# A change to a kernel

A Trainium2 kernel in raw Bass. Each change is traced through the code before it is run; then its result is given, and at the end why.

## The inputs

From the reference program:

~~~python
D_MODEL = 1024
BATCH = 1
SEQ = 256
DEPTH = 2
N_MEM = 256
D_MIX = D_MODEL
CONV_HEADS = 4
CONV_DIM = D_MIX // 4
CONV_WIDTH = 3
REC_HEADS = 4
REC_DIM = D_MIX // 2
REC_HEAD_DIM = REC_DIM // REC_HEADS
REC_EXPAND = 128
REC_FDIM = REC_HEADS * REC_EXPAND
CHUNK = 64
POOL_DIM = D_MIX - CONV_DIM - REC_DIM
POOL_WINDOWS = (2, 4, 8, 16)
POOL_GROUP = POOL_DIM // len(POOL_WINDOWS)
D_IN = 3 * CONV_DIM + 2 * REC_FDIM + 2 * REC_DIM + POOL_DIM
CA_HEADS = 4
CA_HEAD_DIM = D_MODEL // CA_HEADS
D_FF = 2816
ALPHA = (2.0 * DEPTH) ** 0.25
BETA = (8.0 * DEPTH) ** -0.25
LN_EPS = 1e-5
RMS_EPS = 1e-6
DEPTH_2 = 1
PLE_DIM = 256
LRU_WIDTH = D_MODEL
LRU_BLOCKS = 8
LRU_BLOCK = LRU_WIDTH // LRU_BLOCKS
CONV_WIDTH_2 = 4
LRU_C = 8.0
LRU_A_MIN = 0.9
LRU_A_MAX = 0.999
GLA_HEADS = 4
GLA_DK = D_MODEL // 2 // GLA_HEADS
GLA_DV = D_MODEL // GLA_HEADS
GLA_RANK = 16
GLA_TAU = 16.0
GLA_CHUNK = 64
N_EXPERTS = 32
TOP_K = 4
D_FF_2 = D_MODEL
SWIGLU_LIMIT = 7.0
SWIGLU_ALPHA = 1.702
def setup_inputs(seed=0):
    out = dict(first_inputs(seed))
    for name, value in second_inputs(seed + 1).items():
        if name != "x":
            out[name + "_2"] = value
    return out
def setup_inputs(seed=0):
    import zlib
    import numpy as np
    out = dict(_drawn_inputs(seed))
    spreads = {}
    factors = {'rec_norm_g': 4.74,
     'pool_scale': 3.691,
     'ln2_g_2': 8.66,
     'ln2_b_2': 8.146,
     'w_ple_gate_2': 23.656,
     'b_ple_gate_2': 200.0,
     'p_2': 5.97,
     'w_ple_2': 5.932}
    for name, (base, spread) in spreads.items():
        noise = np.random.default_rng([zlib.crc32(name.encode()), seed]).standard_normal(out[name].shape)
        drawn = base * np.exp(spread * noise) if base else spread * noise
        out[name] = __import__('jax').numpy.asarray(drawn.astype(out[name].dtype))
    for name, factor in factors.items():
        out[name] = (out[name] * factor).astype(out[name].dtype)
    return out
~~~

## The kernel

This version passes the check below. Parts that the changes do not touch are left out, as marked.

~~~python
from contextlib import ExitStack, contextmanager
import numpy as np
import concourse.bass as bass
from concourse import mybir
F32 = mybir.dt.float32
F32R = mybir.dt.float32r
U8 = mybir.dt.uint8
ALU = mybir.AluOpType
ACT = mybir.ActivationFunctionType
AX = mybir.AxisListType
P = 128
T = 256
TT = T // P
D = 1024
DT = D // P
LAYERS = 2
FF = 2816
CH = 256
NCH = FF // CH
RING = 12
SLOT = 2048
ALPHA = (2.0 * LAYERS) ** 0.25
ALPHA2 = 2.0 ** 0.25
# ... lines 24 to 29 left out
CAP = 64
# ... lines 31 to 41 left out
WORK = 20804
HDH, HDL, MEMH = Q, PR, MEMT
WH, XH, XL, ML = 6, 9, 10, 11
LNP = {0: KT, 1: PR, 2: KT, 3: IG, "A": IG, "B": IG}
BDOWN, BUPROWS, ROUTER, BEFORE = 5120, TH + 1024, 20000, 20256
EXTRA = (1024, Y, XC, IG, V, R)
CELLS = (6, 7, 8, 9, 10, 11, 0, 1, 12, 13, 2, 3, 4, 5, 14, 15, 16, 17)
TURN = len(CELLS) // 6
TURNS = (EXPERTS - 2) // TURN
# ... lines 51 to 56 stand in the diff
        self.old_place, self.old_per = None, None
        self.slots = {}
        self.iters = {}
    def turn(self):
        self.old_place, self.old_per = self.place, self.per
        self.place, self.per = {}, {}
class Line:
    def __init__(self, book, sem, key, unit=1):
        self.book, self.sem, self.key, self.unit = book, sem, key, unit
        self.n, self.loops = 0, []
    def add(self, name):
        self.n += 1
        assert (self.key, name) not in self.book.place, (self.key, name)
        self.book.place[self.key, name] = (self.n, tuple(self.loops))
        return self.sem
    def at(self, name, plus=0, **iters):
        if self.book.old_place is None:
            return 1
        n, loops = self.book.old_place[self.key, name]
        v = plus + n
        for loop in loops:
            per = self.book.old_per[self.key, loop]
            it = iters[loop] if loop in iters else self.book.iters[loop]
            if per and not (isinstance(it, int) and it == 0):
                v = v + it * per
        return v * self.unit
@contextmanager
def counted(book, eng, name, n, lines, also=None):
    start = [ln.n for ln in lines]
    for ln in lines:
# ... lines 87 to 93 left out
    for ln, s in zip(lines, start):
        ln.loops.pop()
        ln.book.per[ln.key, name] = ln.n - s
        ln.n = s + (ln.n - s) * n
class Fork:
    def __init__(self, book, eng, name, lines):
        self.book, self.eng, self.name, self.lines = book, eng, name, lines
        self.start = [ln.n for ln in lines]
        self.most = list(self.start)
    def end(self, branch, offset):
        for i, ln in enumerate(self.lines):
            self.book.place[ln.key, (self.name, branch)] = (ln.n, ())
            if self.book.old_place is not None:
                ends = [self.book.old_place[ln.key, (self.name, b)][0] for b in ("few", "many")]
                if max(ends) > ln.n:
                    if ln.n > self.start[i]:
# ... lines 110 to 115 stand in the diff
        self.book.place[ln.key, mark + (branch,)] = (ln.n, ())
        if self.book.old_place is not None:
            most = max(self.book.old_place[ln.key, mark + (b,)][0] for b in ("few", "many"))
            if most > ln.n:
                self.eng.wait_ge(ln.sem, ln.n)
                self.eng.sem_inc(ln.sem, most - ln.n)
                ln.n = most
    def join(self, name=None):
        for ln, n in zip(self.lines, self.most):
            ln.n = n
            if name:
                self.book.place[ln.key, name] = (n, ())
# ... lines 128 to 144 left out
def program(nc, book, a):
    book.iters = {}
    with ExitStack() as ctx:
        def sb(name, shape, dt=F32):
            return ctx.enter_context(nc.sbuf_tensor(name, shape, dt))
        def line(name, unit=1):
            return Line(book, ctx.enter_context(nc.semaphore(name)), name, unit)
        with nc.sbuf_tensor("ring", [P, RING, SLOT], F32) as ring, nc.sbuf_tensor("work", [P, WORK], F32) as work:
            pass
        ring_halves = [sb(f"ring_halves{i}", [P, SLOT], F32R) for i in range(RING)]
        work_halves, at = {}, 0
# ... lines 156 to 162 left out
        hn = sb("hn", [P, TT, D])
        hT = sb("hT", [P, DT, T])
        ident = sb("ident", [P, P])
        ones = sb("ones", [P, P])
# ... lines 167 to 172 left out
        stat = sb("stat", [P, TT, 2, 6])
        mv = sb("mv", [P, TT, 2])
        rstd = sb("rstd", [P, TT])
        small = sb("small", [P, 64])
# ... lines 177 to 179 left out
        epsc = sb("epsc", [P, 3])
# ... lines 181 to 183 left out
        ps = ctx.enter_context(nc.psum_tensor("ps", [P, 8, 512], F32))
        loaded = [line(f"loaded{s}", 16) for s in range(RING + len(EXTRA))]
        used = [line(f"used{s}") for s in range(RING + len(EXTRA))]
        emptied = [line(f"emptied{b}") for b in range(8)]
        pe_full = line("pe_full")
        act_done = line("act_done")
        dve_done = line("dve_done")
# ... lines 191 to 194 left out
        h_ready = line("h_ready")
# ... lines 196 to 201 left out
        out_done = line("out_done", 16)
        passed = ctx.enter_context(nc.semaphore("passed"))
        slot_of = book.slots
        order = split_order()
        place_of = {name: n for n, name in enumerate(order)}
        def w(off, size, shape=None, **kw):
            v = work[:, off:off + size]
            return v.rearrange(shape, **kw) if shape else v
# ... lines 210 to 233 left out
        def t_bank(tag, t):
            first = 4 + 2 * t if tag[0] == "B" else 2 * t if tag[0] != 1 else 2 - 2 * t
            return first
        def col(name, i, n=1):
            if name in COLS_EVEN_ODD:
                at = 16 + 8 * (i % 2) + COLS_EVEN_ODD[name] + i // 2
                return cols[:, 2, at:at + 1]
            for b, group in enumerate((COLS1, COLS2, COLS3)):
                at = 0
                for nm, rows in group:
                    if nm == name:
                        return cols[:, b, at + i:at + i + n]
                    at += rows
# ... lines 247 to 254 left out
        def before_ln(tag):
            n, L = tag if len(tag) == 2 else (tag[0], 0)
            return {0: ("x",) if L == 0 else (3, L - 1), 1: (0, L), 2: (1, L), 3: (2, L), "A": (3, LAYERS - 1),
                    "B": ("A",)}[n]
        def cell(s):
            return ring[:, s, :] if s < RING else w(EXTRA[s - RING], SLOT)
# ... lines 261 to 266 stand in the diff
        def plain(eng):
            eng.sem_inc(passed, 1)
        block = ctx.enter_context(nc.Block())
        @block.sync
        def _(sp):
            xin = a["x"].rearrange("a (t p) n -> p (a t) n", p=P)
            sp.dma_start(ident[:], a["c_ident"]).then_inc(x_in[0].add("ident"), 16)
            for t in range(TT):
                sp.dma_start(h[:, t, :], xin[:, t, :]).then_inc(x_in[t].add("x"), 16)
            pos, size = [0], [WH]
            def load(name, src, shape, part=P, **kw):
# ... lines 278 to 288 left out
                sp.wait_ge(used[s].sem, used[s].at(name))
                sp.dma_start(dst, src).then_inc(loaded[s].sem, 16)
            def load_pair(name, second, src):
# ... lines 292 to 295 left out
                for x, i in ((name, s), (second, s2)):
                    used[i].add(x)
                    slot_of[x] = i
                    sp.wait_ge(used[i].sem, used[i].at(x))
                    plain(sp)
                if s < RING:
                    sp.dma_start(ring[:, s:s + 2, :].rearrange("p s n -> p (s n)"), src).then_inc(loaded[s].sem, 16)
# ... lines 303 to 305 left out
                elif s == RING + 2:
                    sp.wait_ge(h_ready.sem, h_ready.at(("h", ("A",))))
                    sp.wait_ge(dve_done.sem, dve_done.at("rows"))
                else:
                    sp.wait_ge(pe_full.sem, pe_full.at(("ple", 1, 1)))
                    sp.wait_ge(dve_done.sem, dve_done.at(("y", "g", 3)))
                lo, step = EXTRA[s - RING], EXTRA[s2 - RING] - EXTRA[s - RING]
                dst = w(lo, 2 * step, "p (s n) -> p s n", s=2)[:, :, 0:SLOT]
                sp.dma_start(dst, src.rearrange("p (s n) -> p s n", s=2)).then_inc(loaded[s].sem, 16)
# ... lines 315 to 318 left out
            def ln_params(tag, g, b, i=0):
                at = LNP[tag[0]]
                sp.wait_ge(h_ready.sem, h_ready.at(("h", before_ln(tag))))
# ... lines 322 to 324 left out
            def params():
                sp.dma_start(cnt[:], a["c_cnt"]).then_inc(prm.add("cnt"), 16)
                sp.dma_start(brout[:], a["b_router_2"]).then_inc(prm.add("brout"), 16)
                def row(name, b, at):
# ... lines 329 to 331 left out
                    sp.dma_start(work[at:at + v.shape[0], Y + b * P:Y + b * P + P], v)\
                        .then_inc(prm.add(("row", name)), 16)
# ... lines 334 to 338 left out
                for nm, at in COLS_EVEN_ODD.items():
                    sp.dma_start(work[at:at + 4, Y + 384:Y + 640], a[nm].rearrange("a (k n) -> (a k) n", n=CH))\
                        .then_inc(prm.add(("row", nm)), 16)
# ... lines 342 to 345 left out
                for L in range(LAYERS):
                    for g in range(4):
                        lo = 64 * (g % 2)
# ... lines 349 to 351 left out
            def ffn(tag, wg, wu, wd):
# ... lines 353 to 356 left out
                def gate(c):
                    load((tag, "gate", c), g[:, L, :, c * CH:c * CH + CH], "p (k n) -> p k n", k=DT)
# ... lines 359 to 440 left out
            sp.wait_ge(dve_done.sem, dve_done.at("scan"))
# ... lines 442 to 445 left out
            sp.dma_start(w(BEFORE, 256), a["c_moe"].rearrange("p a n -> p (a n)")).then_inc(tables.add("before"), 16)
# ... lines 447 to 455 left out
            sp.wait_ge(pe_full.sem, pe_full.at(("O", "g", 3)))
# ... lines 457 to 467 left out
            sp.wait_ge(dve_done.sem, dve_done.at(("y", "g", 3)))
# ... lines 469 to 478 left out
            for j in range(4):
                load(f"pg{j}", rows(wpg, 2 * j), "p (k n) -> p k n", k=2)
            s = pos[0] % RING
            used[s].add("last norm")
            slot_of["last norm"] = s
            sp.wait_ge(used[s].sem, used[s].at("last norm"))
            for i, x in enumerate(("ln2_g_2", "ln2_b_2")):
# ... lines 486 to 497 stand in the diff
                pe.sem_inc(used[s].sem, 1)
            for b in range(8):
                pe.sem_inc(emptied[b].sem, 1)
            def open_bank(b, name):
                emptied[b].add(name)
                pe.wait_ge(emptied[b].sem, emptied[b].at(name))
            def evacuated(b, name):
                pe.wait_ge(emptied[b].sem, emptied[b].at(name, 1))
            def arrived(name, plus=0):
                s = slot_of[name]
                pe.wait_ge(loaded[s].sem, loaded[s].at(name, plus))
                return s
            def release(mm, name):
                mm.then_inc(used[slot_of[name]].sem, 1)
            def full(mm, name):
                mm.then_inc(pe_full.add(name), 1)
# ... lines 514 to 546 left out
            def strip(tag, k):
                return bass.ds(CH * (k // 2) + k % 2, P, step=2) if tag[0] == "A" else slice(k * P, k * P + P)
            def transposes(tag, t, src):
                b = t_bank(tag, t)
                open_bank(b, ("T", tag, t))
                open_bank(b + 1, ("T", tag, t))
                for k in range(DT):
                    if tag != ("x",) and k == 0:
                        pe.wait_ge(dve_done.sem, dve_done.at(("hn half", tag, t)))
                    if tag != ("x",) and k == 4:
                        normed(tag, t)
                    mm = pe.transpose(ps[:, b + k // 4, (k % 4) * P:(k % 4) * P + P], src[:, t, strip(tag, k)],
                                      ident[:])
                full(mm, ("T", tag, t))
            def normed(tag, t):
                pe.wait_ge(dve_done.sem, dve_done.at(("hn", tag, t)))
            def turned_copied(tag, t):
                for b in range(2):
                    evacuated(t_bank(tag, t) + b, ("T", tag, t))
# ... lines 566 to 662 left out
            def level(tag, lv):
# ... lines 664 to 699 left out
            def mix(L):
# ... lines 701 to 716 left out
                for j in range(2):
# ... lines 718 to 720 left out
                    for t in range(TT):
                        if j == 0:
                            open_bank(4 + t, ("ri", L))
                        for k in range(4):
                            tok = slice(t * P, t * P + P)
# ... lines 726 to 990 left out
            def whole_rows(name, lhs, is_first, is_last, here=False):
# ... lines 992 to 998 left out
                mm.then_inc(used[s].sem, 1)
            def gather(name):
                open_bank(2, name)
                for k in range(DT):
                    for t in range(TT):
                        mm = pe.matmul(ps[:, 2, k * CAP:k * CAP + CAP], h[:, t, strip(("A",), k)],
                                       work[:, GS + t * CAP:GS + t * CAP + CAP], start=(t == 0), stop=(t == TT - 1))
                mm.then_inc(pe_full.add(name), 1)
            def combine(name):
                for t in range(TT):
                    for half in range(2):
                        lo = half * CAP
# ... lines 1011 to 1018 stand in the diff
                def gate_up(ph):
                    for x in range(2):
                        open_bank(x, (ph, "gu", x))
                    copied = (ph, "GT") if ph == TAIL[-1] else (ph, "xg")
                    pe.wait_ge(emptied[2].sem, emptied[2].at(copied))
                    for k in range(DT):
                        name = weight(ph, "u", k)
                        s = arrived(name) if k % 2 == 0 else slot_of[name]
                        for x in range(2):
                            for lo, c0 in ((0, 0), (CAP, D)):
                                mm = pe.matmul(ps[lo:lo + CAP, x, :],
                                               work[:, XG + k * CAP:XG + k * CAP + CAP],
                                               cell(s)[:, c0 + 512 * x:c0 + 512 * x + 512],
                                               start=(k == 0), stop=(k == DT - 1))
# ... lines 1033 to 1038 stand in the diff
                    for f in range(4):
                        mm = pe.transpose(ps[:, x, f * P:f * P + P],
                                          gut[:, bass.ds(512 * x + f, P, step=4)], ident[:])
                    full(mm, (ph, "gut", x))
                def gates_turned(ph):
                    open_bank(2, (ph, "GT"))
                    if ph == TAIL[-1]:
                        pe.wait_ge(dve_done.sem, dve_done.at("last gates"))
# ... lines 1047 to 1049 left out
                def down(ph):
                    open_bank(3, (ph, "y"))
                    for j in range(4):
# ... lines 1053 to 1056 left out
                        for kk in range(2):
                            f = 2 * j + kk
                            for half in range(2):
                                mm = pe.matmul(ps[half * CAP:half * CAP + CAP, 3, :],
                                               work[:, ACTS + f * CAP:ACTS + f * CAP + CAP],
                                               cell(s)[:, kk * D + half * 512:kk * D + half * 512 + 512],
                                               start=(f == 0), stop=(f == DT - 1))
                        mm.then_inc(used[s].sem, 1)
                def expert(ph):
                    gate_up(ph)
# ... lines 1067 to 1075 stand in the diff
                    for i in range(TURN):
# ... lines 1077 to 1085 stand in the diff
                        open_bank(bank, (ph, "all", what, j))
                        for pt in range(2):
                            o = c0 + 512 * (j // 2) + 2 * (j % 2) + pt
                            for k in range(DT):
                                s = slot_of[weight(ph, "u", k)]
# ... lines 1091 to 1094 left out
                                if (j, what, pt) == (3, "u", 1):
                                    mm.then_inc(used[s].sem, 1)
# ... lines 1097 to 1111 left out
                    down(ph, 2)
                    down(ph, 3)
                with counted(book, pe, "many", TURNS, emptied + [pe_full], "e"):
                    for i in range(TURN):
# ... lines 1116 to 1136 stand in the diff
            gather("xg0")
            expert_biases()
            pe.wait_ge(dve_done.sem, dve_done.at("most"))
            lines = emptied + [pe_full]
            fork = Fork(book, pe, "experts", lines)
# ... lines 1142 to 1179 stand in the diff
                ins.then_inc(act_done.add(name), 1)
            def mine(name):
                act.wait_ge(act_done.sem, act_done.at(name))
            def copy_out(bank, dst, src=None):
                nc.scalar.copy(dst, ps[:, bank, :] if src is None else src).then_inc(emptied[bank].sem, 1)
            def pe_group(name):
                act.wait_ge(pe_full.sem, pe_full.at(name))
            def bank_empty(b, name):
                act.wait_ge(emptied[b].sem, emptied[b].at(name, 1))
            def high(name):
                s = slot_of[name]
                act.wait_ge(loaded[s].sem, loaded[s].at(name))
                nc.scalar.copy(high_of(name)[:], ring[:, s, :]).then_inc(hi_done.add(name), 1)
# ... lines 1193 to 1197 left out
            def evac_T(tag, t, gname=None, i=None):
                pe_group(("T", tag, t))
                b = t_bank(tag, t)
                tok = slice(t * P, t * P + P)
                if gname is None:
                    copy_out(b, hT[:, 0:4, tok], ps[:, b, :].rearrange("p (k t) -> p k t", k=4))
                    return
                for k in range(4):
                    ins = nc.scalar.activation(hT[:, k, tok], ps[:, b, k * P:k * P + P], ACT.Identity,
                                               bias=col(gname[1], i + k), scale=col(gname[0], i + k))
                ins.then_inc(emptied[b].sem, 1)
            def x_high(tag, t):
# ... lines 1210 to 1212 left out
                tok = slice(t * P, t * P + P)
                done(nc.scalar.copy(xh[:, :, tok], hT[:, :, tok]), ("xhigh", tag, t))
            def root_table():
                nc.scalar.activation(small[:, 61:62], epsc[:, 0:1], ACT.Sqrt)
# ... lines 1217 to 1219 left out
            def ln(tag, gname, i, between=None):
                parts = tail_of(tag)
                for t in range(TT):
                    if t == 1 and between:
                        between()
                    act.wait_ge(dve_done.sem, dve_done.at(("var", tag, t)))
# ... lines 1226 to 1287 left out
            def roots(names, n, eps, bank=0):
                for j, name in enumerate(names):
                    pe_group(name)
                    nc.scalar.activation(work[:, Q + 512 * j:Q + 512 * j + 512], ps[:, bank + j, :], ACT.Sqrt,
                                         bias=epsc[:, eps:eps + 1], scale=1.0 / n).then_inc(emptied[bank + j].sem, 1)
# ... lines 1293 to 1358 left out
            def cross_attention(L):
# ... lines 1360 to 1362 left out
                def expo(hd):
                    b = hd % 2
                    act.wait_ge(dve_done.sem, dve_done.at(("nm", hd, L)))
                    for t in range(TT):
                        ins = nc.scalar.activation(work[:, FQ + 512 * b + t * T:FQ + 512 * b + t * T + T],
                                                   ps[:, b, t * T:t * T + T], ACT.Exp, bias=smax[:, hd, t:t + 1],
                                                   scale=1.0 / 16, accum_out=ssum[:, hd, t:t + 1])
                        if t == 1:
                            ins.then_inc(emptied[b].sem, 1)
                def turned(hd, bank):
# ... lines 1373 to 1458 left out
            for hd in range(HEADS):
# ... lines 1460 to 1463 left out
                ins = nc.scalar.activation(pr[:, hd, :], ps[:, 2 + hd // 2, (hd % 2) * T:(hd % 2) * T + T], ACT.Abs,
                                           bias=col("gla_b_gate_2", hd))
# ... lines 1466 to 1493 left out
            for j in range(4):
# ... lines 1495 to 1499 left out
                nc.scalar.activation(work[:, TH + 512 * (j % 2):TH + 512 * (j % 2) + 512], ps[:, j % 2, :],
                                     ACT.Sigmoid).then_inc(emptied[j % 2].sem, 1)
# ... lines 1502 to 1522 left out
            for t in range(TT):
                act.wait_ge(dve_done.sem, dve_done.at(("rmax", t)))
                done(nc.scalar.activation(work[:, GATES + t * 32:GATES + t * 32 + 32],
                                          work[:, LOGIT + t * 32:LOGIT + t * 32 + 32], ACT.Exp,
                                          bias=small[:, 40 + t:41 + t]), ("rexp", t))
# ... lines 1528 to 1540 left out
            copy_out(2, w(XG, 512))
            def few():
                def expert(ph):
                    pe_group((ph, "gu", 0))
                    copy_out(0, gut[:, 0:512])
                    slot_used(act, weight(ph, "u", DT - 1))
# ... lines 1547 to 1557 stand in the diff
                    copy_out(3, w(YS, 512))
                with counted(book, act, "few", TURNS, [act_done], "e"):
                    for i in range(TURN):
                        expert(i)
                for i in TAIL:
                    expert(i)
            def many():
                def expert(ph):
                    for j in range(4):
                        act.wait_ge(emptied[2 * (j % 2)].sem, emptied[2 * (j % 2)].at((ph, "all", "g", j), 1))
                        done(nc.scalar.activation(w(SG, 512), w(GH, 512), ACT.Sigmoid, scale=SIG_ALPHA), (ph, "sg", j))
                with counted(book, act, "many", TURNS, [act_done], "e"):
                    for i in range(TURN):
# ... lines 1571 to 1605 stand in the diff
            links = [0]
            def done(ins, name):
                ins.then_inc(dve_done.add(name), 1)
            def link(ins):
                links[0] += 1
                name = ("link", links[0])
                ins.then_inc(dve_done.add(name), 1)
                dve.wait_ge(dve_done.sem, dve_done.at(name))
            def mine(name):
                dve.wait_ge(dve_done.sem, dve_done.at(name))
            def pe_group(name):
                dve.wait_ge(pe_full.sem, pe_full.at(name))
            def act_event(name):
                dve.wait_ge(act_done.sem, act_done.at(name))
            def bank_empty(b, name, **iters):
                dve.wait_ge(emptied[b].sem, emptied[b].at(name, 1, **iters))
# ... lines 1622 to 1630 left out
            def evac_T(tag, t, gname=None, i=None):
                pe_group(("T", tag, t))
                b = t_bank(tag, t) + 1
                tok = slice(t * P, t * P + P)
                if gname is None:
                    v.tensor_copy(hT[:, 4:8, tok], ps[:, b, :].rearrange("p (k t) -> p k t", k=4))\
                        .then_inc(emptied[b].sem, 1)
                    return
                for k in range(4):
                    ins = v.tensor_scalar(hT[:, 4 + k, tok], ps[:, b, k * P:k * P + P], col(gname[0], i + 4 + k),
                                          col(gname[1], i + 4 + k), ALU.mult, ALU.add)
                ins.then_inc(emptied[b].sem, 1)
            def x_low(tag, t):
                tok = slice(t * P, t * P + P)
# ... lines 1645 to 1658 left out
            def ln(tag, gname, i, alpha, between=None):
                parts = tail_of(tag)
                dve.wait_ge(h_ready.sem, h_ready.at(("h", before_ln(tag))))
# ... lines 1662 to 1776 left out
            def mix(L):
# ... lines 1778 to 1818 left out
                def gated(j):
                    bank_empty(j, ("ms", "r", j, L))
                    link(v.reciprocal(work[:, Q + 512 * j:Q + 512 * j + 512], work[:, Q + 512 * j:Q + 512 * j + 512]))
                    for uu in range(2):
                        u = 2 * j + uu
                        ins = v.scalar_tensor_tensor(out=work[:, FQ + u * T:FQ + u * T + T],
                                                     in0=ps[:, obank("r", j), uu * T:uu * T + T],
                                                     scalar=col("rec_norm_g", L * 4 + u),
                                                     in1=work[:, Q + u * T:Q + u * T + T], op0=ALU.mult, op1=ALU.mult)
                    ins.then_inc(emptied[obank("r", j)].sem, 1)
                    bank_empty(obank("r", j), ("O", r, j))
                    bank_empty(j, (f"rg{j}", L))
                    done(v.tensor_tensor(work[:, Y + 512 + 512 * j:Y + 1024 + 512 * j],
                                         work[:, Y + 512 + 512 * j:Y + 1024 + 512 * j],
                                         work[:, FQ + 512 * j:FQ + 512 * j + 512], ALU.mult), ("y", "r", j, L))
# ... lines 1834 to 2028 left out
            dve.wait_ge(lnp_in.sem, lnp_in.at((("A",), 1)))
            done(v.tensor_tensor(h[:, 1, :], hn[:, 1, :], w(LNP["A"], D), ALU.mult), "scaled")
# ... lines 2031 to 2042 left out
            done(v.tensor_tensor(h[:, 1, :], h[:, 1, :], w(LNP["A"] + D, D), ALU.add), "rows")
# ... lines 2044 to 2065 left out
            def few():
                def expert(ph, e):
                    dve.wait_ge(pe_full.sem, pe_full.at((ph, "gut", 0), -1))
                    for t in range(TT):
                        pos, _, gate = of_expert(e, t)
# ... lines 2071 to 2075 left out
                    for x in range(2):
# ... lines 2077 to 2084 left out
                        v.tensor_tensor(tiles(uh), gu[:, :, CAP:P], bu, ALU.add).then_inc(emptied[x].sem, 1)
# ... lines 2086 to 2088 left out
                        dve.wait_ge(act_done.sem, act_done.at((ph, "sig", x)))
# ... lines 2090 to 2096 left out
            def many():
                pe_group("bd")
                dve.wait_ge(h_ready.sem, h_ready.at(("h", ("A",))))
                mine("rows")
                biases_out()
                def swish(ph, e, j):
# ... lines 2103 to 2123 left out
                    dve.wait_ge(act_done.sem, act_done.at((ph, "sg", j)))
                    done(v.tensor_tensor(work[:, ACTT + 512 * j:ACTT + 512 * j + 512], uh, sg, ALU.mult), (ph, "act", j))
                def expert(ph, e):
# ... lines 2127 to 2135 left out
                    for b in range(4, 8):
                        bank_empty(b, (ph, "moe"))
                with counted(book, dve, "many", TURNS, [dve_done], "e") as e:
                    for i in range(TURN):
# ... lines 2140 to 2200 stand in the diff
            def done(ins, name):
                ins.then_inc(pool_done.add(name), 1)
            def link(ins):
                name = ("link", pool_done.n)
                ins.then_inc(pool_done.add(name), 1)
                pool.wait_ge(pool_done.sem, pool_done.at(name))
            def residual(tag):
# ... lines 2208 to 2211 left out
                for t in range(1 if tag[0] == "A" else TT):
                    pool.wait_ge(dve_done.sem, dve_done.at(("hn", tag, t)))
                    link(g.tensor_tensor(h[:, t, :], hn[:, t, :], w(at, D), ALU.mult))
                    ins = g.tensor_tensor(h[:, t, :], h[:, t, :], w(at + D, D), ALU.add)
                    if t == 1 or tag[0] == "A":
                        ins.then_inc(h_ready.add(("h", tag)), 1)
                pool.wait_ge(h_ready.sem, h_ready.at(("h", tag)))
            pool.wait_ge(x_in[0].sem, x_in[0].at("x"))
            pool.wait_ge(x_in[1].sem, x_in[1].at("x"))
            pool.sem_inc(h_ready.add(("h", ("x",))), 1)
# ... lines 2222 to 2263 left out
LOGIT, CHOSEN, GATES, GT, POS, GS, GG, TOP = 0, 64, 128, 192, 448, 640, 768, 20512
IOTA = BEFORE + P
BUP, GGT, XG, YS, ACTS = 3072, 3584, 4096, 4608, 5120
GH, UH, SG = 6144, 6656, 7168
ACTT, SGB = 3584, 11776
# ... lines 2269 to 2303 left out
~~~

## The check

Each version is built for the chip and then run in the instruction-level simulator with its race detector on. The run must end, and the outputs must be finite and agree with the reference within bounds. A version can fail by a data race, a semaphore race, a deadlock, NaN or inf, wrong values, a read of memory that it has not written, or a refusal by the build. The simulator fills memory that was never written with NaN and refuses most reads of bytes that still belong to an earlier tile.

## Change 1, to the kernel above

~~~diff
--- before.py
+++ after.py
@@ -51,6 +51,7 @@
 TAIL = (TURN, TURN + 1)
 PTOK, PTURN, PLE = AA, AA + 512, TH
 FIRST_PAIR = WH
+PARTS = ((0, 0, 512), (0, 512, 512), (1, 0, 512), (1, 512, 256), (1, 768, 256))
 class Book:
     def __init__(self):
         self.place, self.per = {}, {}
@@ -110,6 +111,9 @@
                         self.eng.wait_ge(ln.sem, ln.n + offset[i])
                     self.eng.sem_inc(ln.sem, max(ends) - ln.n)
             self.most[i] = max(self.most[i], ln.n)
+            ln.n = self.start[i]
+    def close(self):
+        for i, ln in enumerate(self.lines):
             ln.n = self.start[i]
     def level(self, branch, ln):
         mark = (self.name, "level")
@@ -261,6 +265,7 @@
         def weight(i, what, k):
             return ("moe", i, what, k)
         gut = hT[:].rearrange("p k t -> p (k t)")
+        rows_of = gut[:, 1024:1536]
         def slot_used(eng, name, plus=0, **iters):
             s = slot_of[name]
             eng.wait_ge(used[s].sem, used[s].at(name, plus + 1, **iters))
@@ -486,12 +491,10 @@
                 sp.dma_start(ring[:, s, i * D:i * D + D], a[x][0:1, :].to_broadcast([P, D]))\
                     .then_inc(loaded[s].add("last norm" if i else "last norm scale"), 16)
             out = a["out"].rearrange("a (t p) n -> p (a t) n", p=P)
-            for t in range(TT):
-                for half in range(2):
-                    c = slice(half * 512, half * 512 + 512)
-                    sp.wait_ge(dve_done.sem, dve_done.at(("out", t, half)))
-                    sp.dma_start(out[:, t, c], h[:, t, c]).then_inc(out_done.add((t, half)), 16)
-            sp.wait_ge(out_done.sem, 64)
+            for t, lo, n in PARTS:
+                sp.wait_ge(dve_done.sem, dve_done.at(("out", t, lo, "few")))
+                sp.dma_start(out[:, t, lo:lo + n], h[:, t, lo:lo + n]).then_inc(out_done.add((t, lo)), 16)
+            sp.wait_ge(out_done.sem, 16 * len(PARTS))
         @block.tensor
         def _(pe):
             for s in range(RING + len(EXTRA)):
@@ -1011,8 +1014,8 @@
                         mm = pe.matmul(ps[:, 4 + 2 * t + half, :], work[lo:lo + CAP, GGT + t * P:GGT + t * P + P],
                                        work[lo:lo + CAP, YS:YS + 512], start=False, stop=False,
                                        skip_group_check=True)
-                    if name == "end few":
-                        full(mm, (name, t))
+                        if name == "end few":
+                            full(mm, (name, t, half))
                 if name != "end few":
                     full(mm, name)
             def few():
@@ -1033,6 +1036,21 @@
                             if k == DT - 1 and x == 0:
                                 full(mm, (ph, "gu", 0))
                         mm.then_inc(used[s].sem, 1)
+                def gather_rows(ph):
+                    open_bank(2, (ph, "xg"))
+                    for t in range(TT):
+                        for half in range(2):
+                            mm = pe.matmul(ps[half * CAP:half * CAP + CAP, 2, :],
+                                           work[:, GS + t * CAP:GS + t * CAP + CAP],
+                                           h[:, t, half * 512:half * 512 + 512], start=(t == 0), stop=(t == TT - 1))
+                    full(mm, (ph, "xg"))
+                def rows_turned(ph):
+                    evacuated(2, (ph, "xg"))
+                    open_bank(0, (ph, "xgt"))
+                    for b in range(4):
+                        mm = pe.transpose(ps[:, 0, b * P:b * P + P],
+                                          rows_of[:, bass.ds(CH * (b // 2) + b % 2, P, step=2)], ident[:])
+                    full(mm, (ph, "xgt"))
                 def turned(ph, x):
                     pe.wait_ge(emptied[x].sem, emptied[x].at((ph, "gu", x), 1))
                     emptied[x].add((ph, "gut", x))
@@ -1067,9 +1085,11 @@
                     turned(ph, 0)
                     if ph != TAIL[-1]:
                         pe.wait_ge(sel_ready.sem, sel_ready.at((ph, "sel")))
-                        gather((ph, "xg"))
+                        gather_rows(ph)
                     turned(ph, 1)
                     combine((ph, "back"))
+                    if ph != TAIL[-1]:
+                        rows_turned(ph)
                     gates_turned(ph)
                     down(ph)
                 with counted(book, pe, "few", TURNS, emptied + [pe_full], "e"):
@@ -1077,9 +1097,11 @@
                         expert(i)
                 for i in TAIL:
                     expert(i)
+                gate_bias("few", 0)
                 evacuated(3, (TAIL[-1], "y"))
-                fork.level("few", pe_full)
                 combine("end few")
+                for b in (1, 2, 3):
+                    gate_bias("few", b)
             def many():
                 def gate_up(ph, j):
                     for what, bank, c0 in (("g", 2 * (j % 2), 0), ("u", 2 * (j % 2) + 1, D)):
@@ -1116,21 +1138,63 @@
                         expert(i)
                 for i in TAIL:
                     expert(i)
-                fork.level("many", pe_full)
                 for t in range(TT):
                     for half in range(2):
                         b = 4 + 2 * t + half
                         open_bank(b, "summed")
                         mm = pe.matmul(ps[:, b, :], ident[:], hn[:, t, half * 512:half * 512 + 512],
                                        start=True, stop=True)
-                    full(mm, ("end many", t))
-            def gate_biases(branch):
+                        full(mm, ("end many", t, half))
+                for b in range(4):
+                    gate_bias("many", b)
+            def gate_bias(branch, b):
                 row = arrived("bpg")
-                for b in range(4):
-                    open_bank(b, ("pg", branch))
-                    o = 512 * (b % 2)
-                    mm = pe.matmul(ps[:, b, :], ones[0:1, :], ring[0:1, row, o:o + 512], start=True, stop=False)
-                mm.then_inc(used[row].sem, 1)
+                open_bank(b, ("pg", branch))
+                t, lo, n = PARTS[b]
+                mm = pe.matmul(ps[:, b, 0:n], ones[0:1, :], ring[0:1, row, lo:lo + n], start=True, stop=False)
+                if b == 4:
+                    mm.then_inc(used[row].sem, 1)
+            def gate_part(b, j):
+                t, lo, n = PARTS[b]
+                s = slot_of[f"pg{j}"]
+                for kk in range(2):
+                    mm = pe.matmul(ps[:, b, 0:n], hT[:, 2 * j + kk, t * P:t * P + P],
+                                   ring[:, s, kk * D + lo:kk * D + lo + n], start=False,
+                                   stop=(j == 3 and kk == 1))
+                return mm
+            def gate_projection(branch):
+                last = ("B", branch)
+                def last_turn(t):
+                    b = t_bank(last, t)
+                    for x in range(2):
+                        open_bank(b + x, ("T", last, t))
+                        pe.wait_ge(dve_done.sem, dve_done.at(("hn" if x else "hn half", last, t)))
+                        for k in range(4):
+                            mm = pe.transpose(ps[:, b + x, k * P:k * P + P], hn[:, t, strip(last, 4 * x + k)], ident[:])
+                        full(mm, ("T half", last, t, x))
+                def turned_part(t, j):
+                    if j in (0, 2):
+                        line = dve_done if j else act_done
+                        pe.wait_ge(line.sem, line.at(("turned", last, t, j)))
+                    else:
+                        b = t_bank(last, t) + j // 2
+                        evacuated(b, ("T", last, t))
+                last_turn(0)
+                for n, j in enumerate((0, 2, 1, 3)):
+                    turned_part(0, j)
+                    arrived(f"pg{j}")
+                    for half in range(2):
+                        mm = gate_part(half, j)
+                    if n == 1:
+                        last_turn(1)
+                        gate_bias(branch, 4)
+                full(mm, ("pg", 0, branch))
+                for j in range(4):
+                    turned_part(1, j)
+                for b in (2, 3, 4):
+                    for j in range(4):
+                        mm = gate_part(b, j)
+                    full(mm, ("pg", b, branch))
             pe.wait_ge(h_ready.sem, h_ready.at(("h", ("A",))))
             pe.wait_ge(dve_done.sem, dve_done.at("rows"))
             pe.wait_ge(sel_ready.sem, sel_ready.at("sel0"))
@@ -1142,38 +1206,12 @@
             n = pe.value_load(most[0:1, 0:1])
             with pe.If(n < CAP + 1):
                 few()
-                gate_biases("few")
-                fork.end("few", [0] * 9)
+                gate_projection("few")
+                fork.close()
             with pe.Else():
                 many()
-                gate_biases("many")
-                fork.end("many", [0] * 9)
-            fork.join("experts done")
-            last = ("B",)
-            def gate_part(t, half, j):
-                s = slot_of[f"pg{j}"]
-                for kk in range(2):
-                    mm = pe.matmul(ps[:, 2 * t + half, :], hT[:, 2 * j + kk, t * P:t * P + P],
-                                   ring[:, s, kk * D + half * 512:kk * D + half * 512 + 512],
-                                   start=False, stop=(j == 3 and kk == 1))
-                return mm
-            transposes(last, 0, hn)
-            turned_copied(last, 0)
-            for j in range(2):
-                arrived(f"pg{j}")
-                for half in range(2):
-                    gate_part(0, half, j)
-            transposes(last, 1, hn)
-            for j in (2, 3):
-                arrived(f"pg{j}")
-                for half in range(2):
-                    mm = gate_part(0, half, j)
-            full(mm, ("pg", 0))
-            turned_copied(last, 1)
-            for half in range(2):
-                for j in range(4):
-                    mm = gate_part(1, half, j)
-                full(mm, ("pg", 1, half))
+                gate_projection("many")
+                fork.close()
         @block.scalar
         def _(act):
             def done(ins, name):
@@ -1547,11 +1585,15 @@
                     copy_out(1, gut[:, 512:1024])
                     if ph != TAIL[-1]:
                         pe_group((ph, "xg"))
-                        copy_out(2, w(XG, 512))
+                        copy_out(2, rows_of)
                     for x in range(2):
                         act.wait_ge(dve_done.sem, dve_done.at((ph, "gh", x)))
                         done(nc.scalar.activation(w(SG + 256 * x, 256), w(GH + 256 * x, 256), ACT.Sigmoid,
                                                   scale=SIG_ALPHA), (ph, "sig", x))
+                    if ph != TAIL[-1]:
+                        pe_group((ph, "xgt"))
+                        copy_out(0, w(XG, 512, "p (x b c) -> p b x c", x=2, b=4),
+                                 ps[:, 0, :].rearrange("p (b x c) -> p b x c", b=4, x=2))
                     pe_group((ph, "GT"))
                     nc.scalar.copy(w(GGT, 256), ps[:, 2, 0:256]).then_inc(emptied[2].sem, 1)
                     slot_used(act, weight(ph, "d", 3))
@@ -1571,35 +1613,43 @@
                         expert(i)
                 for i in TAIL:
                     expert(i)
+            def gated(branch):
+                last = ("B", branch)
+                def evac_last(t):
+                    pe_group(("T half", last, t, 0))
+                    b = t_bank(last, t)
+                    tok = slice(t * P, t * P + P)
+                    for k in range(4):
+                        ins = nc.scalar.activation(hT[:, k, tok], ps[:, b, k * P:k * P + P], ACT.Identity,
+                                                   bias=col("ln2_b_2", k), scale=col("ln2_g_2", k))
+                        if k == 1:
+                            done(ins, ("turned", last, t, 0))
+                    ins.then_inc(emptied[b].sem, 1)
+                root_table()
+                for t in range(TT):
+                    act.wait_ge(dve_done.sem, dve_done.at(("var", last, t)))
+                    done(nc.scalar.activation(rstd[:, t:t + 1], mv[:, t, 1:2], ACT.Sqrt, bias=epsc[:, 0:1]),
+                         ("std", last, t))
+                    if t == 0:
+                        evac_last(0)
+                evac_last(1)
+                nc.scalar.activation(small[:, 62:63], epsc[:, 0:1], ACT.Sigmoid)
+                for b, (t, lo, n) in enumerate(PARTS):
+                    pe_group(("pg", b if t else 0, branch))
+                    done(nc.scalar.activation(w(SGB + t * D + lo, n), ps[:, b, 0:n], ACT.Sigmoid),
+                         ("gate", t, lo, branch))
             act.wait_ge(dve_done.sem, dve_done.at("most"))
             fork = Fork(book, act, "experts", [act_done])
             n = act.value_load(most[0:1, 0:1])
             with act.If(n < CAP + 1):
                 few()
-                fork.end("few", [0])
+                gated("few")
+                fork.close()
             with act.Else():
                 many()
-                fork.end("many", [0])
-            fork.join()
-            root_table()
-            for t in range(TT):
-                act.wait_ge(dve_done.sem, dve_done.at(("var", ("B",), t)))
-                done(nc.scalar.activation(rstd[:, t:t + 1], mv[:, t, 1:2], ACT.Sqrt, bias=epsc[:, 0:1]),
-                     ("std", ("B",), t))
-                if t == 0:
-                    evac_T(("B",), t, ("ln2_g_2", "ln2_b_2"), 0)
-            evac_T(("B",), 1, ("ln2_g_2", "ln2_b_2"), 0)
-            nc.scalar.activation(small[:, 62:63], epsc[:, 0:1], ACT.Sigmoid)
-            def gate(t, half):
-                b = 2 * t + half
-                nc.scalar.activation(w(SGB + 512 * b, 512), ps[:, b, :], ACT.Sigmoid).then_inc(emptied[b].sem, 1)
-            pe_group(("pg", 0))
-            gate(0, 0)
-            gate(0, 1)
-            for half in range(2):
-                pe_group(("pg", 1, half))
-                gate(1, half)
-            act.wait_ge(out_done.sem, 64)
+                gated("many")
+                fork.close()
+            act.wait_ge(out_done.sem, 16 * len(PARTS))
         @block.vector
         def _(dve):
             v = nc.vector
@@ -2140,61 +2190,74 @@
                         expert(i, e * TURN + i)
                 for i in TAIL:
                     expert(i, TURN * TURNS + i - TURN)
+            def finish(branch):
+                last = ("B", branch)
+                def joined(t, half):
+                    pe_group(("end " + branch, t, half))
+                    c = slice(half * 512, half * 512 + 512)
+                    b = 4 + 2 * t + half
+                    v.scalar_tensor_tensor(out=hn[:, t, c], in0=h[:, t, c], scalar=ALPHA2, in1=ps[:, b, :],
+                                           op0=ALU.mult, op1=ALU.add).then_inc(emptied[b].sem, 1)
+                def statistics(t):
+                    for half in range(2):
+                        b = 4 + 2 * t + half
+                        dve.wait_ge(emptied[b].sem, emptied[b].at(("T", last, t)))
+                        ins = v.bn_stats(stat[:, t, half, :], hn[:, t, half * 512:half * 512 + 512])
+                    link(ins)
+                    done(v.bn_aggr(mv[:, t, :], stat[:, t, :, :].rearrange("p a b -> p (a b)")), ("var", last, t))
+                def apply_rows(t):
+                    act_event(("std", last, t))
+                    link(v.reciprocal(rstd[:, t:t + 1], rstd[:, t:t + 1]))
+                    for half in range(2):
+                        x = hn[:, t, half * 512:half * 512 + 512]
+                        done(v.tensor_scalar(x, x, mv[:, t, 0:1], rstd[:, t:t + 1], ALU.subtract, ALU.mult),
+                             ("hn" if half else "hn half", last, t))
+                def evac_last(t):
+                    pe_group(("T half", last, t, 1))
+                    b = t_bank(last, t) + 1
+                    tok = slice(t * P, t * P + P)
+                    for k in range(4):
+                        ins = v.tensor_scalar(hT[:, 4 + k, tok], ps[:, b, k * P:k * P + P], col("ln2_g_2", 4 + k),
+                                              col("ln2_b_2", 4 + k), ALU.mult, ALU.add)
+                        if k == 1:
+                            done(ins, ("turned", last, t, 2))
+                    ins.then_inc(emptied[b].sem, 1)
+                joined(0, 0)
+                joined(0, 1)
+                statistics(0)
+                joined(1, 0)
+                apply_rows(0)
+                joined(1, 1)
+                evac_last(0)
+                statistics(1)
+                apply_rows(1)
+                evac_last(1)
+                s = slot_of["last norm"]
+                dve.wait_ge(loaded[s].sem, loaded[s].at("last norm"))
+                for t in range(TT):
+                    mine(("hn", last, t))
+                    link(v.tensor_tensor(h[:, t, :], hn[:, t, :], ring[:, s, 0:D], ALU.mult))
+                    done(v.tensor_tensor(h[:, t, :], h[:, t, :], ring[:, s, D:2 * D], ALU.add), ("h", last, t))
+                for t, lo, n in PARTS:
+                    mine(("h", last, t))
+                    act_event(("gate", t, lo, branch))
+                    x = w(SGB + t * D + lo, n)
+                    link(v.tensor_tensor(x, x, w(PLE + t * D + lo, n), ALU.mult))
+                    y = h[:, t, lo:lo + n]
+                    done(v.tensor_tensor(y, y, x, ALU.add), ("out", t, lo, branch))
+            dve.wait_ge(h_ready.sem, h_ready.at(("h", ("A",))))
             fork = Fork(book, dve, "experts", [dve_done])
             n = dve.value_load(most[0:1, 0:1])
             with dve.If(n < CAP + 1):
                 few()
-                fork.end("few", [0])
+                fork.level("few", dve_done)
+                finish("few")
+                fork.close()
             with dve.Else():
                 many()
-                fork.end("many", [0])
-            fork.join()
-            last = ("B",)
-            def joined(t):
-                for half in range(2):
-                    c = slice(half * 512, half * 512 + 512)
-                    v.scalar_tensor_tensor(out=hn[:, t, c], in0=h[:, t, c], scalar=ALPHA2,
-                                           in1=ps[:, 4 + 2 * t + half, :], op0=ALU.mult, op1=ALU.add)\
-                        .then_inc(emptied[4 + 2 * t + half].sem, 1)
-            def statistics(t):
-                for half in range(2):
-                    bank_empty(4 + 2 * t + half, "experts done")
-                    ins = v.bn_stats(stat[:, t, half, :], hn[:, t, half * 512:half * 512 + 512])
-                link(ins)
-                done(v.bn_aggr(mv[:, t, :], stat[:, t, :, :].rearrange("p a b -> p (a b)")), ("var", last, t))
-            def apply_rows(t):
-                act_event(("std", last, t))
-                link(v.reciprocal(rstd[:, t:t + 1], rstd[:, t:t + 1]))
-                for half in range(2):
-                    x = hn[:, t, half * 512:half * 512 + 512]
-                    done(v.tensor_scalar(x, x, mv[:, t, 0:1], rstd[:, t:t + 1], ALU.subtract, ALU.mult),
-                         ("hn", last, t) if half else ("hn half", last, t))
-            dve.wait_ge(h_ready.sem, h_ready.at(("h", ("A",))))
-            pe_group(("end few", 0))
-            joined(0)
-            statistics(0)
-            pe_group(("end few", 1))
-            joined(1)
-            apply_rows(0)
-            statistics(1)
-            evac_T(last, 0, ("ln2_g_2", "ln2_b_2"), 0)
-            apply_rows(1)
-            evac_T(last, 1, ("ln2_g_2", "ln2_b_2"), 0)
-            s = slot_of["last norm"]
-            dve.wait_ge(loaded[s].sem, loaded[s].at("last norm"))
-            for t in range(TT):
-                mine(("hn", last, t))
-                link(v.tensor_tensor(h[:, t, :], hn[:, t, :], ring[:, s, 0:D], ALU.mult))
-                done(v.tensor_tensor(h[:, t, :], h[:, t, :], ring[:, s, D:2 * D], ALU.add), ("h", last, t))
-            for t in range(TT):
-                mine(("h", last, t))
-                for half in range(2):
-                    b = 2 * t + half
-                    bank_empty(b, "experts done")
-                    x = w(SGB + 512 * b, 512)
-                    link(v.tensor_tensor(x, x, w(PLE + 512 * b, 512), ALU.mult))
-                    y = h[:, t, half * 512:half * 512 + 512]
-                    done(v.tensor_tensor(y, y, x, ALU.add), ("out", t, half))
+                fork.level("many", dve_done)
+                finish("many")
+                fork.close()
         @block.gpsimd
         def _(pool):
             g = nc.gpsimd
~~~

### Trace

1. The hunks, in order.
- `PARTS`: five output pieces (t, lo, n); piece b uses PSUM bank b, 0 to 4.
- `Fork.close`: rewinds `ln.n` and evens no counts.
- `rows_of = gut[:, 1024:1536]`: a new scratch inside `hT`.
- SP: five output DMAs, waits on `("out", t, lo, "few")`, `out_done` at 80.
- PE `combine`: `full` per (t, half) for "end few".
- PE `gather_rows` (bank 2) and `rows_turned` (bank 0, name `xgt`) replace `gather((ph, "xg"))`.
- PE: `fork.level` on `pe_full` removed; `gate_bias(branch, b)`, `gate_part`, `gate_projection` move inside each branch; banks 0 to 7, `emptied`, `pe_full`.
- ACT: bank 2 is copied to `rows_of`, bank 0 to `XG`; `gated(branch)`; new `act_done` names `turned` and `gate`.
- DVE: `finish(branch)` inside each branch, after `fork.level(branch, dve_done)`.

2. Does SP's wait on the "few" name hold in both branches? `level` raises `dve_done` to the larger count, and `finish` adds the same names in the same order in both. The values agree. Five DMAs of 16 give 80, which SP and ACT both wait for.

3. Are the new operands legal? `gather_rows` writes `ps[half*64:half*64+64, 2, :]`, 64 partitions by 512 fp32, one bank, from `lhsT` of shape [128, 64]. The order is (t0,h0) start, (t0,h1) start, (t1,h0), (t1,h1). The Trainium skill, PSUM — Partial Sum Buffer, states that a first matmul clears the written-bits only on the 32-partition quadrants it writes. Half 0 covers quadrants 0 and 1, half 1 covers 2 and 3, so both sums survive. `rows_turned` transposes [128, 128] strided slices of `rows_of` into bank 0, columns 0 to 511.

4. Does `XG` keep its layout? The old layout is `XG[p, k*64+c]` with feature 256*(k//2) + k%2 + 2p. `rows_of[x*64+c, n]` holds feature 512x + n of slot c. Transpose b gives `ps[p, b*128 + x*64 + c]` = feature 512x + 256*(b//2) + b%2 + 2p. The copy sends this to `XG` offset x*256 + b*64 + c, so k = 4x + b. Then k//2 = 2x + b//2 and k%2 = b%2, which gives 512x + 256*(b//2) + b%2 + 2p. The two layouts match.

5. Are the counts of `emptied[0]` and `emptied[2]` balanced? Bank 0 now has three names per expert (`gu`, `gut`, `xgt`) and three increments: ACT's copy, DVE's line 2085, ACT's new copy. `open_bank(0, xgt)` waits for DVE's increment. Bank 2 keeps `xg` and `GT`. `evacuated(2, (ph, "xg"))` orders ACT's write of `rows_of` before the transposes read it. The next write of `rows_of` follows `pe_group((ph, "xg"))` of the next expert, whose matmuls come after those transposes.

6. Who orders the write of `XG` before the next `gate_up` reads it? The wait `emptied[2].at(copied)` is unchanged. Let the first name in the branch, `(0,"xg")`, be at value m; the first trip's wait at m is met by line 1541's copy of `xg0`. For the next expert, `at((ph,"xg"))` is met by the previous `GT` copy. That copy is another instruction, but it follows the `XG` copy on ACT's queue, so its increment covers the `XG` copy too. `open_bank(0, (ph, "gu", 0))` at the top of `gate_up` closes it as well: its value counts the increment attached to the `XG` copy itself. For `TAIL[-1]` the previous name on bank 0 is `xgt` of `TAIL[0]`, so the same line holds. The overwrite of `XG` follows `pe_group((ph, "xgt"))`, after all `gate_up` matmuls of that expert.

7. Does the few loop close a cycle? PE's `rows_turned` needs DVE's line 2085 for x = 0, which needs `gut 0`, issued earlier. ACT reaches `pe_group(xgt)` after both sigmoids, which need DVE's `gh` and PE's `turned(ph, 1)`, also earlier than `rows_turned`. DVE's `at((ph,"gut",0), -1)` still lands on the name before `gut 0`, since `xgt` is added after `back`. `gates_turned` lines 1047 to 1049 are left out. No cycle appears.

8. Banks 4 to 7 in the tail. In "few", `("T", last, t)` is the first name after the accumulation opens, and its value is met by `joined`'s increment; in "many" it follows "summed" likewise. `statistics` waits on that same value, which orders the write of `hn` before `bn_stats`. For bank 4: `T` at a, met by `joined(0,0)`; ACT's `evac_last(0)` makes a+1; `gate_bias(branch, 4)` opens at a+1; `evacuated(4, T)` also waits a+1. No further increment reaches bank 4, as the sigmoid now counts on `act_done`. `joined(0,0)` reads bank 4 while the matmul for bank 5 runs, which is another bank.

9. Does the tail deadlock? PE: `last_turn(0)` needs `hn half` and `hn` of t = 0; DVE gives them after `joined(1,0)`, which needs only `combine`. `gate_bias("few", 1..3)` need earlier evacuations. At n = 0 PE needs ACT's `turned 0`, at n = 1 DVE's `turned 2` from `evac_last(0)`, which needs `T half (0,1)`, already issued. `last_turn(1)` needs `apply_rows(1)`, which needs `std 1`; ACT gives it after `evac_last(0)` and `var 1`. Each need points backwards.

10. `turned_part`: j = 0 reads `hT` k = 0, 1 after the increment on k = 1; j = 2 reads k = 4, 5; j = 1 and 3 wait on banks 4 and 5 (6 and 7 for t = 1). The increment on k = 1 stands for k = 0 too: the Trainium skill, PSUM — Partial Sum Buffer, calls the ACT and DVE queues strict FIFO, with engine-attached updates firing on completion. `stop` falls on j = 3, last in both orders.

11. Accumulation groups. Banks 0 and 1 take t = 0 halves; bank 2 takes t = 1 columns 0 to 511, bank 3 columns 512 to 767, bank 4 columns 768 to 1023. Each opens with `start=True` in `gate_bias` before its `gate_part`. Bank 4's bias follows its evacuation and precedes its parts. `SGB + t*D + lo` equals the old `SGB + 512*b` layout, and `PLE` likewise.

12. Removed waits. `mv`, `stat` and `rstd` slices for t = 0 and 1 are disjoint. The `hT` writes of `evac_last` follow `T half`, after the last PE reads of `gut` and `rows_of`. The wait on `h_ready` moved earlier, to a value the pool reaches without the experts. `most` is still loaded by each engine, and every cross-engine name in the tail carries its branch. `combine("end few")` is still behind `evacuated(3, ...)`. The wait that guards `GGT` in `down` lies in lines 1053 to 1056, left out.

13. Weighing. No certain fault follows from the printed lines. The riskiest new accesses are the PE read of `XG` now written from bank 0, closed by `open_bank(x, (ph, "gu", x))`, and the reuse of bank 4, closed by `open_bank(b, ("pg", branch))` at a+1. A residual risk is a race in left-out lines. The forecast is a pass.

Verdict before the run: it passes the check (chance of passing: 77 in 100).

### Result

The version passed the check. It also gave the right result on a Trainium2 chip.

## Why change 1 passed

A near version failed with a data race:

~~~text
PsumBankConflict: PSUM bank conflict (core 0): Activation READ(ps) and the earlier PE WRITE(ps) both use PSUM bank 3, partitions 0-31, and nothing orders them: the earlier instruction is PE instruction #11570 and engine Activation is only synchronized with PE instructions through #11562.
Prior Instruction I-11651 :  PE Matmult out=[dt.float32@ps_set+1792:[[4096, 128], [1, 256]]] in=[dt.float32@ring_set+9984:[[24576, 128], [1, 256]], dt.float32@hT_set+1920:[[2048, 128], [1, 128]]] start_tensor_calc=False stop_tensor_calc=False tile_size=(128, 128) tile_position=(0, 0)  update:S[pe_full]++1
[cut]
~~~

From that version to this one:

~~~diff
--- before.py
+++ after.py
@@ -1151,14 +1151,15 @@
                 row = arrived("bpg")
                 open_bank(b, ("pg", branch))
-                o = 512 * (b % 2)
-                mm = pe.matmul(ps[:, b, :], ones[0:1, :], ring[0:1, row, o:o + 512], start=True, stop=(b == 3))
-                if b == 3:
+                t, lo, n = PARTS[b]
+                mm = pe.matmul(ps[:, b, 0:n], ones[0:1, :], ring[0:1, row, lo:lo + n], start=True, stop=False)
+                if b == 4:
                     mm.then_inc(used[row].sem, 1)
-            def gate_part(t, j, lo, n):
+            def gate_part(b, j):
+                t, lo, n = PARTS[b]
                 s = slot_of[f"pg{j}"]
                 for kk in range(2):
-                    mm = pe.matmul(ps[:, 2 * t + lo // 512, lo % 512:lo % 512 + n], hT[:, 2 * j + kk, t * P:t * P + P],
+                    mm = pe.matmul(ps[:, b, 0:n], hT[:, 2 * j + kk, t * P:t * P + P],
                                    ring[:, s, kk * D + lo:kk * D + lo + n], start=False,
-                                   stop=(n == 512 and j == 3 and kk == 1), skip_group_check=(n < 512))
+                                   stop=(j == 3 and kk == 1))
                 return mm
             def gate_projection(branch):
@@ -1184,14 +1185,15 @@
                     arrived(f"pg{j}")
                     for half in range(2):
-                        mm = gate_part(0, j, 512 * half, 512)
+                        mm = gate_part(half, j)
                     if n == 1:
                         last_turn(1)
+                        gate_bias(branch, 4)
                 full(mm, ("pg", 0, branch))
                 for j in range(4):
                     turned_part(1, j)
-                for t, lo, n in PARTS[2:]:
+                for b in (2, 3, 4):
                     for j in range(4):
-                        mm = gate_part(t, j, lo, n)
-                    full(mm, ("pg", t, lo, branch))
+                        mm = gate_part(b, j)
+                    full(mm, ("pg", b, branch))
             pe.wait_ge(h_ready.sem, h_ready.at(("h", ("A",))))
             pe.wait_ge(dve_done.sem, dve_done.at("rows"))
@@ -1633,9 +1635,8 @@
                 evac_last(1)
                 nc.scalar.activation(small[:, 62:63], epsc[:, 0:1], ACT.Sigmoid)
-                for t, lo, n in PARTS:
-                    pe_group(("pg", 0, branch) if t == 0 else ("pg", t, lo, branch))
-                    o = t * D + lo
-                    done(nc.scalar.activation(w(SGB + o, n), ps[:, 2 * t + lo // 512, lo % 512:lo % 512 + n],
-                                              ACT.Sigmoid), ("gate", t, lo, branch))
+                for b, (t, lo, n) in enumerate(PARTS):
+                    pe_group(("pg", b if t else 0, branch))
+                    done(nc.scalar.activation(w(SGB + t * D + lo, n), ps[:, b, 0:n], ACT.Sigmoid),
+                         ("gate", t, lo, branch))
             act.wait_ge(dve_done.sem, dve_done.at("most"))
             fork = Fork(book, act, "experts", [act_done])
~~~

The weakest place is the tail, where ACT's sigmoid reads one gate piece from PSUM while PE still accumulates the next. The deciding rule is in the message and in the Trainium skill, PSUM — Partial Sum Buffer: two engines on one bank and quadrant collide, even on disjoint columns.

The near version wrote `ps[:, 2 * t + lo // 512, lo % 512:lo % 512 + n]`, which puts both `(1, 512, 256)` and `(1, 768, 256)` in bank 3. In the message, `ps_set+1792` is 3·512+256, `hT_set+1920` is 7·256+128 (k = 7, t = 1), and `ring_set+9984` is 4·2048+1024+768. That is the last matmul of piece 768. ACT is synchronized only through #11562, eight matmuls before #11570, which is the last matmul of piece 512. The read is therefore the sigmoid of piece 512, whose wait covers only its own group; the sigmoid of piece 768 waits for #11570 itself.

The passing version writes `ps[:, b, 0:n]`, one bank per piece, and ACT reads bank b after `pe_group(("pg", b if t else 0, branch))`; PE does not write that bank again. The fifth piece takes bank 4, where `open_bank(b, ("pg", branch))` in `gate_bias(branch, 4)` waits for the increment that ends ACT's `evac_last(0)`. The near version on a chip: not run.

The trace in hindsight. Steps 11 and 8 decided it: one bank per piece, bank 4 reopened at a+1. The trace never asked whether the sigmoid reads a bank that PE still writes, the risk the near version exposed.

Step 12 is false in "every cross-engine name in the tail carries its branch": `"bpg"`, `f"pg{j}"` and `"last norm"`, waited on inside both branches, carry none.

Step 12's "wait that guards `GGT` in `down`" is a guess at left-out lines; the printed `down` reads `ACTS`, and `combine` reads `GGT`. Step 8's "first name after the accumulation opens" also rests on left-out lines. Step 5's three names per expert on bank 0 do not hold for `TAIL[-1]`, which skips `rows_turned` and has two names and two increments.

The run settles step 13's residual race only for the branch these inputs take.

To carry over. When a matmul output is split into finer pieces so that ACT or DVE can read one early, compute each piece's PSUM bank and check that no piece read early shares a bank and quadrant with one PE still writes; disjoint columns do not help. A bank borrowed for an extra piece needs a wait on its last evacuation before the `start=True` matmul.
